# A change to a kernel

A Trainium2 kernel in raw Bass. Each change is traced through the code before it is run; then its result is given, and at the end why.

## The inputs

From the reference program:

~~~python
D_MODEL = 1024
BATCH = 1
SEQ = 512
DEPTH = 2
DEC_BATCH = 8
DEC_SEQ = 16
PAST_LEN = 512
CHUNK = 64
N_AB = (DEPTH + 1) // 2
N_ATT = DEPTH // 2
D_A = D_MODEL // 2
HEAD_A = 64
H_A = D_A // HEAD_A
DECAY_LORA = 64
AAA_LORA = 64
GATE_LORA = 128
A_COLS = 3 * D_A + DECAY_LORA + AAA_LORA + GATE_LORA
LNX_EPS = 64e-5
D_B = D_MODEL - D_A
GROUP_CH = 16
N_GROUPS = D_B // GROUP_CH
P_STATE = 64
AB_COLS = A_COLS + D_B
HEAD_DIM = 64
N_HEADS = D_MODEL // HEAD_DIM
N_KV = 4
GQ = N_HEADS // N_KV
WINDOW = 128
WIN_CHUNKS = WINDOW // CHUNK
WIN_BUF = min(WINDOW, PAST_LEN)
QKV_COLS = (N_HEADS + 2 * N_KV) * HEAD_DIM
SCALE = HEAD_DIM ** -0.5
D_FF = 4 * D_MODEL
RMS_EPS = 1e-6
kernel_name = 'hybrid_rwkv7_s5_swa_stream_step'
~~~

The reference program's inputs, by name, type and shape:

~~~text
x_prompt: float32 [1, 512, 1024]
x_sample: float32 [8, 16, 1024]
state_rwkv: float32 [1, 8, 8, 64, 64]
state_shift: float32 [1, 8, 1792]
state_ssm_re: float32 [1, 8, 32, 64]
state_ssm_im: float32 [1, 8, 32, 64]
cache_k: float32 [1, 8, 128, 4, 64]
cache_v: float32 [1, 8, 128, 4, 64]
norm_mix: float32 [2, 1024]
norm_ffn: float32 [2, 1024]
ab_w_in: float32 [1, 1024, 2304]
ab_mu: float32 [1, 1792]
rwkv_w0: float32 [1, 512]
rwkv_w2: float32 [1, 64, 512]
rwkv_a0: float32 [1, 512]
rwkv_a2: float32 [1, 64, 512]
rwkv_g2: float32 [1, 128, 512]
rwkv_k_k: float32 [1, 512]
rwkv_k_a: float32 [1, 512]
rwkv_r_k: float32 [1, 8, 64]
rwkv_lnx_w: float32 [1, 512]
rwkv_lnx_b: float32 [1, 512]
s5_lam_re: float32 [1, 32, 64]
s5_lam_im: float32 [1, 32, 64]
s5_log_dt: float32 [1, 32]
s5_b_re: float32 [1, 32, 64, 16]
s5_b_im: float32 [1, 32, 64, 16]
s5_c_re: float32 [1, 32, 16, 64]
s5_c_im: float32 [1, 32, 16, 64]
s5_d: float32 [1, 512]
s5_w_glu: float32 [1, 512, 512]
ab_w_out: float32 [1, 1024, 1024]
att_w_qkv: float32 [1, 1024, 1536]
att_q_norm: float32 [1, 64]
att_k_norm: float32 [1, 64]
att_sinks: float32 [1, 16]
att_w_out: float32 [1, 1024, 1024]
ffn_w1: float32 [2, 1024, 4096]
ffn_w2: float32 [2, 4096, 1024]
~~~

## The kernel

This version passes the check below. Parts that the changes do not touch are left out, as marked.

~~~python
from contextlib import ExitStack
import concourse.bass as bass
from concourse import mybir
F32 = mybir.dt.float32
F32R = mybir.dt.float32r
ALU = mybir.AluOpType
ACT = mybir.ActivationFunctionType
AX = mybir.AxisListType
P = 128
D = 1024
KT = D // P
NP_TOK, NB, ST = 512, 8, 16
T = NP_TOK + NB * ST
HALF = T // 2
NPAIR = 4
A_TILES = 14
ZW = 1 + NP_TOK + NB * (1 + ST)
CH = 64
NCH = NP_TOK // CH
L5 = 8
NC5 = T // L5
NCP = NP_TOK // L5
NPR5 = 16
SLOT = 2048
FF_TILES = 16
# ... lines 26 to 31 stand in the diff
N_IN, N_OUT, N_FF, N_QKV = 9, 4, 8, 6
SLOTS = N_IN + N_OUT + 4 * N_FF + N_QKV + N_OUT + 4 * N_FF
AB_ORDER = [4, 5, 6, 7, 0, 1, 2, 3]
QKV_TILES = [8, 9, 10, 11, 0, 1, 2, 3, 4, 5, 6, 7]
NORM_TILES = [t for t in QKV_TILES if t < 10]
UNITS, KV_UNITS, N_EARLY = 20, 5, 15
GAPS = (18, 36, 57, 75, 96)
IN_TILES = [12, 13, 14, 15, 16, 17, 0, 1, 4, 5, 8, 9, 2, 3, 6, 7, 10, 11]
PRM = {}
_at = 0
for _name, _n in (("mu", 14), ("w0", 4), ("a0", 4), ("k_k", 4), ("k_a", 4), ("r_k", 4), ("lnw", 4), ("lnb", 4),
                  ("g", 32), ("qn", 1), ("kn", 1), ("eps", 1), ("eps_q", 1), ("eps_ln", 1), ("halfpi", 1), ("d5", 4), ("lre", 16),
                  ("lim", 16), ("ldt", 16), ("sinkp", 16), ("sinks", 8), ("qrow", 64)):
    PRM[_name] = (_at, _n)
    _at += _n
PRM_COLS = _at
C_ID, C_ONE, C_BD, C_PS, C_SS = 0, 1, 2, 3, 4
C_I64 = 5 * P
C_L1, C_U1, C_LV = C_I64 + 64, C_I64 + 128, C_I64 + 192
C_ROW = C_LV + 5 * 64
C_M16 = C_ROW + 4
C_RST = C_M16 + 16
CST_COLS = C_RST + T
def hybrid_step(nc, xT, w, prm, cst, shift, w2a2, g2, wglu, bc5, h05, s0, ckT, cv, cko, cvo,
                y, o_shift, o_srw, o_prw, o_s5p, o_s5s, o_kv, o_ck, o_cv):
    with ExitStack() as ctx:
        def sb(name, shape, dt=F32, c=ctx):
            return c.enter_context(nc.sbuf_tensor(name, shape, dt))
        PS = ctx.enter_context(nc.psum_tensor("PS", [P, 8, 512], F32))
        X = sb("X", [P, KT, T])
        WR = sb("WR", [P, 2, SLOT])
        PR = sb("PR", [P, PRM_COLS])
        CS = sb("CS", [P, CST_COLS])
        SC = sb("SC", [P, 4, T])
        ZL = sb("ZL", [P, A_TILES, 1 + NB])
        HP = sb("HP", [P, 8])
        SK = sb("SK", [P, 24])
        KN = sb("KN", [P, 20])
        with ExitStack() as c0:
            GM = sb("GM", [P, 5 * 512], F32, c0)
            TT = sb("TT", [P, 5 * 256], F32, c0)
            W2 = sb("W2", [P, 512], F32, c0)
            AR2 = sb("AR2", [P, 5, 2, P], F32, c0)
        WH = sb("WH", [P, 2, SLOT], F32R)
        WL = sb("WL", [P, 2, SLOT], F32R)
        with ExitStack() as c1:
            HH = sb("HH", [P, FF_TILES, T], F32R, c1)
            HL = sb("HL", [P, FF_TILES, T], F32R, c1)
            XH = sb("XH", [P, KT, T], F32R, c1)
            XL = sb("XL", [P, KT, T], F32R, c1)
        XHB, XLB = HH[:, 0:KT], HH[:, KT:2 * KT]
        with ExitStack() as c3:
            with ExitStack() as c10:
                GH = sb("GH", [P, 2, NCH, 64], F32, c10)
                GS = sb("GS", [P, 2, NB, 64], F32, c10)
                SG = sb("SG", [P, NCH + 1, 64], F32, c10)
                AR1 = sb("AR1", [P, 5, 2, P], F32, c10)
                TOK = sb("TOK", [P, 5, 5, P], F32, c10)
                AU = sb("AU", [P, 5, 2, 2, 64], F32, c10)
                XM = sb("XM", [P, 5 * 128], F32, c10)
                S0 = sb("S0", [P, NB, 64], F32, c10)
                SRO = sb("SRO", [P, NB, 64], F32, c10)
                PEND = sb("PEND", [P, 2, 16], F32, c10)
            sb("LOW", [P, 2 * KT, T], F32, c3)
            Z = sb("Z", [P, A_TILES, ZW], F32, c3)
            UF = sb("UF", [P, 4, L5, NC5], F32, c3)
            with ExitStack() as c4:
                M1T = sb("M1T", [P, 2, 4, P], F32, c4)
                M1 = sb("M1", [P, 2, 4, P], F32, c4)
                BBP = sb("BBP", [P, 2, 4, 32], F32, c4)
                sb("PAD5", [P, 256], F32, c4)
                TM = sb("TM", [P, 4, 576], F32, c4)
                PW = sb("PW", [P, 2, NPR5, L5 + 1], F32, c4)
                sb("PAD6", [P, 256], F32, c4)
                BC = sb("BC", [P, 4, NPR5, 16], F32, c4)
                BB = sb("BB", [P, 2, NPR5, 16], F32, c4)
                S5 = sb("S5", [P, 16, NPR5], F32, c4)
                RHO = sb("RHO", [P, 4, NCP], F32, c4)
                HE = sb("HE", [P, 2, NPR5], F32, c4)
                HB = sb("HB", [P, 2, 3, NPR5, NB], F32, c4)
# ... lines 112 to 156 left out
        SPL = CS[:, C_PS * P:C_PS * P + 256]
# ... lines 158 to 175 left out
        def cstt(i):
            return CS[:, i * P:(i + 1) * P]
        IDN, ONES, BD = cstt(C_ID), cstt(C_ONE), cstt(C_BD)
        I64 = CS[:, C_I64:C_I64 + 64]
        RST = CS[:, C_RST:C_RST + T]
        RSTD = CS[:, C_RST:C_RST + T]
        ROWM = CS[:, C_ROW:C_ROW + 4]
        MASK16 = CS[:, C_M16:C_M16 + 16]
        def half_mask(at):
            return CS[:, at:at + 64]
# ... lines 186 to 191 left out
        params_in, cst_in, rst_in = sem("params_in"), sem("cst_in"), sem("rst_in")
# ... lines 193 to 211 left out
        y5_done, g_sq, g_arg, g_tanh, g_out = sem("y5_done"), sem("g_sq"), sem("g_arg"), sem("g_tanh"), sem("g_out")
# ... lines 213 to 304 left out
        def _(sp):
# ... lines 306 to 310 left out
            sp.dma_start(CS[:, 0:C_RST], cst[:, 0:C_RST]).then_inc(cst_in, 16)
# ... lines 312 to 339 left out
            for a in range(4):
                sp.wait_ge(g_out, a + 1)
# ... lines 342 to 428 left out
        def _(pe):
            mm, tr = nc.tensor.matmul, nc.tensor.transpose
            def norm(L):
# ... lines 432 to 434 left out
                for h in range(2):
                    last = mm(PS[:, 4 + h, 0:HALF], ONES, SC[:, 3, h * HALF:(h + 1) * HALF], start=True, stop=True)
# ... lines 437 to 440 left out
                    pe.wait_ge(xn_lo, n * KT + k + 1)
                return wait
            def slot_as_ready(name, xh, xl, kt, wait, order, L=None):
                s0 = stages[name][0]
                pe.wait_ge(w_split, 2 * s0 + 2)
                wh = WH[:, s0 % 2].rearrange("p (k c) -> p k c", k=kt)
                wl = WL[:, s0 % 2].rearrange("p (k c) -> p k c", k=kt)
                if s0 > 0:
                    pe.wait_ge(unit_evac, 2 * s0)
                for n, k in enumerate(order):
                    wait(n)
                    for j in range(2):
                        for h in (range(2) if kt == KT else [j]):
                            out = PS[:, 2 * j + (h if kt == KT else 0), 0:HALF]
                            cols = slice(h * HALF, (h + 1) * HALF)
                            wc = slice(j * P, (j + 1) * P) if kt == KT else slice(0, P)
                            mm(out, wh[:, k, wc], xh[:, k, cols], start=(n == 0), stop=False)
                            mm(out, wh[:, k, wc], xl[:, k, cols], start=False, stop=False)
                            last = mm(out, wl[:, k, wc], xh[:, k, cols], start=False, stop=(n == kt - 1))
                        if n == kt - 1:
                            last.then_inc(unit_done, 1)
                    if L is not None and n == (KT - 1 if L == 0 else 2):
                        norm(L)
            def slot(name, i, u, xh, xl, kt, bank0=0, between=None):
                s0 = stages[name][0]
                par = (s0 + u) % 2
                pe.wait_ge(w_split, 2 * i + 2 * (s0 + 1))
                wh = WH[:, par].rearrange("p (k c) -> p k c", k=kt)
                wl = WL[:, par].rearrange("p (k c) -> p k c", k=kt)
                for j in range(2):
                    bank = 2 * j if j or not bank0 else bank0
                    if (not isinstance(i, int) or 2 * (s0 + i) + j > 1) and bank < 4:
                        pe.wait_ge(unit_evac, 2 * i + (2 * s0 + j - 1))
                    for h in (range(2) if kt == KT else [j]):
                        out = PS[:, bank + (h if kt == KT else 0), 0:HALF]
                        cols = slice(h * HALF, (h + 1) * HALF)
                        wc = slice(j * P, (j + 1) * P) if kt == KT else slice(0, P)
                        for k in range(kt):
                            mm(out, wh[:, k, wc], xh[:, k, cols], start=(k == 0), stop=False)
                            mm(out, wh[:, k, wc], xl[:, k, cols], start=False, stop=False)
                            last = mm(out, wl[:, k, wc], xh[:, k, cols], start=False, stop=(k == kt - 1))
                            if h == 1 and k == kt - 1 and between:
                                last.then_inc(unit_done, 1)
                            if between:
                                between(48 * j + 24 * h + 3 * k + 3)
                    if not between:
                        last.then_inc(unit_done, 1)
            def stage(name, xh, xl, kt, wait=None, order=None, L=None):
                if wait:
                    slot_as_ready(name, xh, xl, kt, wait, order or range(kt), L)
                    slot(name, 1, 1, xh, xl, kt)
                with pe.Fori(1 if wait else 0, stages[name][1] // 2) as i:
                    for u in range(2):
                        slot(name, 2 * i + u, u, xh, xl, kt)
            def s5_transposes(j5):
                pe.wait_ge(m1t_ready, j5 + 1)
                if j5 > 0:
                    pe.wait_ge(gs5_evac, j5)
                    pe.wait_ge(xs_evac, 2 * j5)
                for ri in range(2):
                    for j in range(4):
                        last = tr(PS[:, 4 + ri, j * P:(j + 1) * P], M1T[:, ri, j], IDN)
                    last.then_inc(m1_transposed, 1)
            def s5_ends(j5):
                pe.wait_ge(u_relayout[j5], 16 * L5)
                pe.wait_ge(m1_ready, 2 * j5 + 2)
                for ri in range(2):
                    for j in range(4):
                        for g in range(2):
                            q = slice(64 * g, 64 * g + 64)
                            last = mm(PS[q, 4 + ri, j * NC5:(j + 1) * NC5], M1[:, ri, j, q], UC[:, j5, 4 * g + j],
                                      start=True, stop=True)
                    last.then_inc(xs_done, 1)
            def s5_kernel(j5):
                pe.wait_ge(cl_ready, j5 + 1)
                pe.wait_ge(bbp_ready, j5 + 1)
                pe.wait_ge(xs_evac, 2 * j5 + 1)
                for j in range(4):
                    for ri in range(2):
                        last = mm(PS[32 * j:32 * j + 32, 4, 0:P], BBP[:, ri, j],
# ... lines 521 to 530 stand in the diff
                        mm(out, TOE[:, 2 * j + g], UC[:, j5, 4 * g + j], start=True, stop=False)
                        for ri in range(2):
                            last = mm(out, CL[q, ri, j, 1:1 + L5].rearrange("p t c -> p (t c)"), HS[q, ri, j],
                                      start=False, stop=(ri == 1))
                last.then_inc(y5_done, 1)
            S5_AT = {(4, 1): (s5_transposes, 0), (5, 1): (s5_ends, 0), (7, 0): (s5_kernel, 0), (9, 0): (s5_y, 0),
                     (9, 1): (s5_transposes, 1), (10, 0): (s5_ends, 1), (10, 1): (s5_kernel, 1), (12, 0): (s5_y, 1),
                     (12, 1): (s5_transposes, 2), (13, 0): (s5_ends, 2), (13, 1): (s5_kernel, 2), (15, 0): (s5_y, 2),
                     (15, 1): (s5_transposes, 3), (16, 0): (s5_ends, 3), (16, 1): (s5_kernel, 3), (17, 1): (s5_y, 3)}
            def beside(i):
                def part(n):
                    at = (2 * i + (n - 1) // 48, (n - 1) // 24 % 2)
                    if n % 24 == 0 and at in S5_AT:
                        step, j5 = S5_AT[at]
                        step(j5)
                return part
            def glu(j):
                if j == 0:
                    pe.wait_ge(glu_w_in, 16)
                pe.wait_ge(*((bonus_ready, j + 2) if j + 1 < NPAIR else (ab_out, j)))
                for k in range(4):
                    if j == 0:
                        pe.wait_ge(y_relayout[k], 16 * 8)
                    for h in range(2):
                        last = mm(PS[:, 6 + h, 0:HALF], WG[:, k, j * P:(j + 1) * P],
                                  UF[:, k, 4 * h:4 * h + 4, :].rearrange("p t c -> p (t c)"),
                                  start=(k == 0), stop=(k == 3))
                last.then_inc(glu_done, 1)
            def halves(bank, a, x):
                for h in range(2):
                    last = mm(PS[:, bank + h, 0:HALF], a, x[:, h * HALF:(h + 1) * HALF], start=True, stop=True)
                return last
            def wa(p, low):
                if p == 0 and low == 0:
                    pe.wait_ge(lora_act, 2)
                    pe.wait_ge(lora_w_in, 16)
                if p > 0 and low == 0:
                    pe.wait_ge(u0_ready, p)
                if p > 0 and low == 1:
                    pe.wait_ge(wa_act, 2 * p + 1)
                if p > 1 and low == 1:
                    pe.wait_ge(oc_ready, p - 1)
                r = slice(64 * low, 64 * low + 64)
                halves(wa_bank(p, low), W2[r, p * P:(p + 1) * P], TL[r, 0]).then_inc(wa_done, 1)
            def kk(p):
                pe.wait_ge(kk_sq, p + 1)
                pe.wait_ge(wa_act, 2 * p + 2)
                for t in range(5):
                    last = mm(PS[:, kk_bank(p), 2 * t:2 * t + 2], TP[:, 4, t * P:(t + 1) * P], BD[:, 0:P:64],
                              start=True, stop=True)
                last.then_inc(kk_sum, 1)
            def kk_back(p):
                pe.wait_ge(kk_inv, p + 1)
                if p > 1:
                    pe.wait_ge(ln_scaled, p - 1)
                for t in range(5):
                    last = mm(PS[:, kk_back_bank(p) + t // 4, (t % 4) * P:(t % 4 + 1) * P], TP[:, 4, t * P:(t + 1) * P], IDN,
                              start=True, stop=True)
                last.then_inc(kk_spread, 1)
            def ln_mean(p):
                if p + 2 < NPAIR:
                    pe.wait_ge(wa_act, 2 * (p + 2) + 1)
                elif p + 1 < NPAIR:
                    pe.wait_ge(u0_ready, p + 2)
                pe.wait_ge(o_ready, p + 1)
                halves(ln_bank(p), BD, LO(p)).then_inc(ln_sum, 1)
            def ln_squares(p):
                pe.wait_ge(ln_sq, p + 1)
                for t in range(5):
                    last = mm(PS[:, ln_bank(p), 2 * t:2 * t + 2], LO(p)[:, t * P:(t + 1) * P], BD[:, 0:P:64],
                              start=True, stop=True)
                last.then_inc(ln_sum, 1)
            def ln_back(p):
                pe.wait_ge(ln_inv, p + 1)
                if p + 2 < NPAIR:
                    pe.wait_ge(kk_norm, p + 3)
                for t in range(5):
                    last = mm(PS[:, ln_bank(p) + t // 4, (t % 4) * P:(t % 4 + 1) * P], LS[:, t * P:(t + 1) * P], IDN,
                              start=True, stop=True)
                last.then_inc(ln_spread, 1)
# ... lines 611 to 633 left out
            def outputs(p):
# ... lines 635 to 640 left out
                for s in range(NB):
                    a = NP_TOK + s * ST
                    for hh in range(2):
                        last = mm(PS[half(hh), 7, a - HALF:a - HALF + ST], S0[half(hh), s], RT(p)[half(hh), a:a + ST],
                                  start=True, stop=True)
                last.then_inc(oo_done, 1)
            def by_token(p, i):
# ... lines 648 to 651 left out
                tr(PS[:, b, 0:P], BETA[:, cols], IDN)
                tr(PS[:, b, P:2 * P], KAPPA(p)[:, cols], IDN)
                tr(PS[:, b, 2 * P:3 * P], RKV[:, 2, cols], IDN)
                tr(PS[:, b, 3 * P:4 * P], ARS[p % 2][:, t, 0], IDN).then_inc(tr_done, 1)
# ... lines 656 to 672 left out
            def values_in(p):
# ... lines 674 to 676 left out
                else:
                    pe.wait_ge(g_out, 4)
# ... lines 679 to 869 left out
            def value_rows(lo, hi):
# ... lines 871 to 873 left out
                for n in range(lo, hi):
                    if n >= 4:
                        pe.wait_ge(vw_ready, n - 3)
                    for i in range(2):
                        if n < NCH:
                            last = tr(PS[:, 4 + n % 4, i * P:(i + 1) * P], VP[:, i, n * CH:n * CH + P], IDN)
                        else:
                            a = CH + NP_TOK + (n - NCH) * ST
                            last = tr(PS[0:ST, 4 + n % 4, i * P:(i + 1) * P], VP[:, i, a:a + ST], IDN)
# ... lines 883 to 890 left out
            def query_back(p):
# ... lines 892 to 894 left out
                for a in range(2):
                    last = mm(PS[:, 0 if p < 3 else 3, a * P:(a + 1) * P], SPL[:, a * P:(a + 1) * P], IDN, start=True, stop=True)
# ... lines 897 to 928 left out
            def transposes(i):
# ... lines 930 to 933 left out
                for g in range(4):
                    last = tr(PS[0:kk, 6, g * P:(g + 1) * P], ee(i)[:, g * kk:(g + 1) * kk], IDN)
# ... lines 936 to 977 left out
            def ao_part(j, ks):
# ... lines 979 to 982 left out
                for k in ks:
                    pe.wait_ge(o_lo, KV_UNITS * (k // 2 + 1))
                    for h in range(2):
                        out, cols = PS[:, 2 * j + h, 0:HALF], slice(h * HALF, (h + 1) * HALF)
# ... lines 987 to 1052 left out
        def _(act):
            o = sequencer(act, act_seq)
            fn = nc.scalar.activation
            def halves(bank):
                return PS[:, bank:bank + 2, 0:HALF]
            def h2(ap):
                return ap.rearrange("p (h t) -> p h t", h=2)
            def norm(L, n):
# ... lines 1061 to 1078 left out
                fn(h2(RSTD), halves(4), ACT.Sqrt, bias=prm_col("eps"), scale=1.0 / D).then_inc(rms_ready, 1)
# ... lines 1080 to 1121 left out
            def gelu_tanh(j5):
                act.wait_ge(g_arg, j5 + 1)
                if j5 > 0:
                    act.wait_ge(g_out, j5)
# ... lines 1126 to 1195 left out
            def tile_o0(p):
                act.wait_ge(ro_done, p + 1)
                fn(O0.rearrange("p (i c k) -> p i c k", c=2, k=64), PS[:, 6:8, 0:HALF].rearrange("p c (i k) -> p i c k", k=64),
# ... lines 1199 to 1392 left out
        def _(dve):
# ... lines 1394 to 1399 left out
            def halves(bank):
                return PS[:, bank:bank + 2, 0:HALF]
# ... lines 1402 to 1408 left out
            def rstd(L):
                dve.wait_ge(rms_ready, L + 1)
                o(v.reciprocal(RSTD, RSTD))
            def evac_in(u):
                dve.wait_ge(unit_done, u + 1)
                tile, bank = IN_TILES[u], 6 if u == 2 else 2 * (u % 2)
                ps, c0 = [PS[:, bank, 0:HALF], PS[:, bank + 1, 0:HALF]], NP_TOK - HALF
                if tile < A_TILES:
                    tt(Z[:, tile, 1:1 + HALF], ps[0], RSTD[:, 0:HALF], M)
                    tt(Z[:, tile, 1 + HALF:1 + NP_TOK], ps[1][:, 0:c0], RSTD[:, HALF:NP_TOK], M)
                    zs = Z[:, tile, 1 + NP_TOK:ZW].rearrange("p (b t) -> p b t", b=NB)
                    last = tt(zs[:, :, 1:1 + ST], ps[1][:, c0:HALF].rearrange("p (b t) -> p b t", b=NB),
                              RSTD[:, NP_TOK:T].rearrange("p (b t) -> p b t", b=NB), M)
                else:
                    uf, c5 = UF[:, tile - A_TILES], HALF // L5
                    tt(uf[:, :, 0:c5], ps[0].rearrange("p (c t) -> p t c", t=L5),
                       RSTD[:, 0:HALF].rearrange("p (c t) -> p t c", t=L5), M)
                    tt(uf[:, :, c5:NCP], ps[1][:, 0:c0].rearrange("p (c t) -> p t c", t=L5),
                       RSTD[:, HALF:NP_TOK].rearrange("p (c t) -> p t c", t=L5), M)
                    us, rs = [x.rearrange("p (b h t) -> p h t b", h=2, t=L5) for x in (ps[1][:, c0:HALF], RSTD[:, NP_TOK:T])]
# ... lines 1429 to 1625 left out
            def gelu_out(j5):
                dve.wait_ge(g_tanh, j5 + 1)
                stt(UC[:, j5].rearrange("p (i j) c -> p i (j c)", i=2), GT.rearrange("p i j c -> p i (j c)"), 1.0,
                    PS[:, 6:8, 0:4 * NC5], A, M).then_inc(g_out, 1)
# ... lines 1630 to 1929 left out
            def add_halves_norm(name, L):
                u0 = unit0(name)
                dve.wait_ge(unit_evac, u0)
                for k in range(KT):
                    for j in range(2):
                        dve.wait_ge(unit_done, u0 + 2 * k + j + 1)
                        xk = X[:, k, j * HALF:(j + 1) * HALF]
                        tt(xk, PS[:, 2 * j, 0:HALF], xk, A).then_inc(unit_evac, 1)
                    norm_low(L, NORM_AT[L], k)
            def add_halves(name):
                u0 = unit0(name)
                dve.wait_ge(unit_evac, u0)
                with dve.Fori(0, KT) as i:
                    for j in range(2):
                        dve.wait_ge(unit_done, 2 * i + (u0 + j + 1))
                        xk = X[:, bass.ds(i, 1), j * HALF:(j + 1) * HALF].rearrange("p a t -> p (a t)")
                        tt(xk, PS[:, 2 * j, 0:HALF], xk, A).then_inc(unit_evac, 1)
            def hidden(name, hidx):
                u0, b = unit0(name), FF_TILES * hidx
                with dve.Fori(0, FF_TILES // 2) as i:
                    for j in range(2):
                        dve.wait_ge(unit_done, 2 * i + (u0 + j + 1))
                        stt(h2(SC[:, j]), halves(2 * j), 0.0, h2(RSTD), ALU.max, M).then_inc(unit_evac, 1)
# ... lines 1953 to 1971 left out
            def qkv_evac(j):
# ... lines 1973 to 1975 left out
                tt(h2(dst), halves(2 * (j % 2)), h2(RSTD), M).then_inc(unit_evac, 1)
# ... lines 1977 to 2193 left out
~~~

## The check

Each version is built for the chip and then run in the instruction-level simulator with its race detector on. The run must end, and the outputs must be finite and agree with the reference within bounds. A version can fail by a data race, a semaphore race, a deadlock, NaN or inf, wrong values, a read of memory that it has not written, or a refusal by the build. The simulator fills memory that was never written with NaN and refuses most reads of bytes that still belong to an earlier tile.

## Change 1, to the kernel above

~~~diff
--- before.py
+++ after.py
@@ -26,6 +26,7 @@
 KEYS = 80
 EXPM05 = 0.6065306597126334
 GELU_C = 0.7978845608028654
+IDLE = 6
 GELU_ROOT = 0.044715 ** 0.5
 TWO_PI_HI, TWO_PI_LO = 6.28125, 0.0019353071795864769
 ROUND = 12582912.0
@@ -521,10 +522,12 @@
                                   CL[:, ri, j, 0:L5].rearrange("p t c -> p (t c)"), start=(ri == 0), stop=(ri == 1))
                 last.then_inc(g5_done, 1)
             def s5_y(j5):
+                if j5 > 0:
+                    pe.wait_ge(g_out, j5)
+                for h in range(IDLE):
+                    mm(PS[:, 6 + h % 2, 0:HALF], IDN, CS[:, 0:HALF], start=True, stop=True)
                 pe.wait_ge(toe_in, 16 * L5 * (j5 + 1))
                 pe.wait_ge(hs_ready, j5 + 1)
-                if j5 > 0:
-                    pe.wait_ge(g_out, j5)
                 for j in range(4):
                     for g in range(2):
                         q, out = slice(64 * g, 64 * g + 64), PS[:, 6 + g, j * NC5:(j + 1) * NC5]
~~~

### Trace

1. The diff, in order.
   - Hunk 1 adds the module constant `IDLE = 6`.
   - Hunk 2, in `s5_y`, moves `if j5 > 0: pe.wait_ge(g_out, j5)` ahead of the waits on `toe_in` and `hs_ready`.
   - Between them it adds six matmuls of `IDN` by `CS[:, 0:HALF]` into `PS[:, 6 + h % 2, 0:HALF]`, that is banks 6 and 7, with no semaphore increment.

2. Shapes. T = 512 + 8·16 = 640, so `HALF` = 320. The output is 128 × 320 fp32, or 1280 bytes of a 2048-byte bank. h = 0, 2, 4 go to bank 6 and h = 1, 3, 5 to bank 7. `IDN` is `CS[:, 0:128]` and the moving operand is `CS[:, 0:320]`, both F32 in SBUF. `norm` already multiplies `ONES` by 320 F32 columns of `SC` into `PS[:, 4 + h, 0:HALF]`, the same form. The operands are legal and no space grows.

3. Who writes `CS[:, 0:320]`? One DMA, `sp.dma_start(CS[:, 0:C_RST], cst[:, 0:C_RST]).then_inc(cst_in, 16)`, covers all 320 columns. `s5_transposes(0)` at (4, 1) already reads `IDN` on PE, as does `norm` for `ONES`; the `cst_in` wait itself is in left-out lines, but one count covers the whole transfer. Could a later write overlap? `SPL` starts at C_PS·P = 384 and `RSTD` at `C_RST`, both above column 319. The printed lines show no later writer below 320.

4. First trip, j5 = 0, at (9, 0). No wait precedes the six matmuls, whereas the old code stood behind `hs_ready` 1. Could an earlier tenant of banks 6 and 7 still be read? `evac_in` reads bank 6 and 7 for u == 2, `bank = 6 if u == 2`. The hook (9, 0) is slot i = 4, j = 1, h = 0, k = 7, giving n = 48 + 0 + 21 + 3 = 72, `(n - 1) // 48` = 1, at = (9, 0). On entering that j, PE passed `pe.wait_ge(unit_evac, 2 * i + (2 * s0 + j - 1))`, with s0 = 0: 8 + 0 = 8. `evac_in` runs on DVE, a strict FIFO queue, and even if unit 8 had already been counted, eight increments taken in unit order include unit 2. Thus the evacuation of unit 2 has finished.

5. Other users of banks 6 and 7 before (9, 0). `s5_transposes`, `s5_ends` and `s5_kernel` write banks 4 and 5; the input slots use banks 0 to 3 apart from unit 2. `glu`, `outputs`, `tile_o0` and `transposes` use 6 or 7 but belong to later phases, judging by the printed schedule. No printed reader remains at j5 = 0.

6. Middle trip, j5 = 1, at (12, 0). `y5_done` of j5 = 0 leads to the GELU on ACT and DVE. Its last PSUM read printed is the `stt` in `gelu_out`, reading `PS[:, 6:8, 0:4 * NC5]` and carrying `.then_inc(g_out, 1)`. `gelu_out` first waits on `g_tanh`, at the end of the chain. The moved wait, `g_out` ≥ 1, stands before the first idle matmul, so the readers of those 320 columns are done. For j5 = 3 at (17, 1), `g_out` ≥ 3 does the same.

7. Can the moved wait close a cycle? All three waits were already required before any PE work of this step, and none is dropped. `g_out` j5 follows from the earlier `y5_done`, already issued. The idle matmuls signal nothing, and nothing between the waits was a PE increment. The order of the three is immaterial to progress.

8. Does residue reach the result? NC5 = 640/8 = 80, so four j groups fill columns 0 to 319 of each bank. Every group begins with `mm(out, TOE[...], ..., start=True, stop=False)`, which the Trainium skill, "PSUM — Partial Sum Buffer", says clears the bits of the bank and overwrites. The two following matmuls accumulate on it before the next group starts. Is idle-to-real order safe on PE? "TensorE: Matmul & The Clock Gate" states that MATMULs start and end in program order, and all use the full row tile here or the existing 64-row forms after them.

9. Does the hook break an open accumulation? At k = 7 the stage's group in bank 2 has had `stop=True`, and banks 6 and 7 are separate from it, so no bits are lost. `y5_done` still hangs on the last real matmul.

10. Weighing. The riskiest access is the unguarded write to bank 6 at j5 = 0; the line that closes it is the `unit_evac` wait of value 8 in `slot`. Later trips are closed by `g_out`. Constants are finite and results are overwritten. The forecast is a pass, with a residual doubt over left-out users of banks 6 and 7.

Verdict before the run: it passes the check (chance of passing: 92 in 100).

### Result

The version passed the check. It also gave the right result on a Trainium2 chip.

## Why change 1 passed

A near version failed with a data race:

~~~text
RaceCondition: Single-core race (core 0)
WRITE(CS) without proper synchronization with prior op READ(CS) which is PE instruction #1089, but this WRITE is only synchronized with PE instructions through #1084. The current op is SDMA packets on HWDGE queue of Activation (qActDynamicHW) engines 0,1,2,3,4,5,6,7,8,9,10,11,12,13,14,15 (#42 on engine 0).
Prior Instruction I-1612 :  PE Matmult out=[dt.float32@PS_set+3072:[[4096, 128], [1, 320]]] in=[dt.float32@CS_set+1172:[[1812, 128], [1, 320]], dt.float32@CS_set:[[1812, 128], [1, 128]]] start_tensor_calc=True stop_tensor_calc=True tile_size=(128, 128) tile_position=(0, 0) 
[cut]
~~~

From that version to this one:

~~~diff
--- before.py
+++ after.py
@@ -526,5 +526,5 @@
                     pe.wait_ge(g_out, j5)
                 for h in range(IDLE):
-                    mm(PS[:, 6 + h % 2, 0:HALF], IDN, RSTD[:, (h % 2) * HALF:(h % 2 + 1) * HALF], start=True, stop=True)
+                    mm(PS[:, 6 + h % 2, 0:HALF], IDN, CS[:, 0:HALF], start=True, stop=True)
                 pe.wait_ge(toe_in, 16 * L5 * (j5 + 1))
                 pe.wait_ge(hs_ready, j5 + 1)
~~~

The added reads were the easiest place to break. `RST` and `RSTD` name the same columns, `CS[:, C_RST:C_RST + T]`, so those bytes have more than one life. This version reads `IDN` and `CS[:, 0:HALF]`, columns 0 to 319. `C_RST` is 1172, and `SPL` starts at 384. The printed writer of columns 0 to 319 is the one DMA that increments `cst_in`.

The near version streamed `RSTD`. Its message names a PE matmul reading `CS_set+1172` into `PS_set+3072`, which is bank 6: an idle matmul with h even. A DMA on the Activation queue writes CS, synchronized only through PE #1084, while the read is #1089. That DMA is likely the load of the `RST` mask that `rst_in` counts; its line is left out. No wait covered this new PE reader, #1089. The rule comes from the message: a write must be ordered after every earlier read of the bytes it overwrites.

The written banks hold too. At j5 = 0 the `unit_evac` wait of 8 puts the evacuation of unit 2 first. Later trips stand behind the moved `pe.wait_ge(g_out, j5)`, after the printed read in `gelu_out`. The first real matmul of each column group has `start=True` and overwrites the idle product. The near version on a chip: not run.

The trace in hindsight. The forecast was right. Step 3 decided the operand: it placed the streamed columns below `SPL` at 384 and `C_RST`, and the pass bears out that the later write of the near run, whose columns the cut message does not print, does not reach them unordered. Steps 4 and 6 closed the two banks: hook (9, 0) gives n = 72 and a wait of 8, and `g_out` covers later trips.

Step 3 left the `cst_in` wait to unprinted lines, step 4 the increments of `evac_in`, and step 5 the remaining users of banks 6 and 7. The pass settles these for the simulator's checker, and the chip gave the right result in the run reported.

To carry over. When filler matmuls are added to an engine, check whether the columns they read are rewritten later under another name, and whether that writer waits for the new reader; check the output banks' last readers as well.
